# A change to a kernel

A Trainium2 kernel in raw Bass. Each change is traced through the code before it is run; then its result is given, and at the end why.

## The inputs

From the reference program:

~~~python
D_MODEL = 1024
BATCH = 1
SEQ = 256
DEPTH = 1
N_MEM = 256
HEAD_DIM = 64
FOX_HEADS = D_MODEL // HEAD_DIM
FOX_W = FOX_HEADS * HEAD_DIM
SB_HEADS = D_MODEL // HEAD_DIM
SB_W = SB_HEADS * HEAD_DIM
LRU_W = D_MODEL
LRU_BLOCKS = D_MODEL // HEAD_DIM
LRU_BW = LRU_W // LRU_BLOCKS
LRU_CONV = 4
LRU_C = 8.0
MEM_HEADS = 4
MEM_HD = D_MODEL // MEM_HEADS
MEM_W = MEM_HEADS * MEM_HD
N_BRANCH = 4
BRANCH_W = D_MODEL
D_FF = ((8 * D_MODEL // 3 + 255) // 256) * 256
FFN_CONV = 3
Q_BLOCK = 128
EPS = 1e-6
N_IN = 3 * FOX_W + FOX_HEADS + 2 * LRU_W + 3 * SB_W + MEM_W + N_BRANCH * D_MODEL
DEPTH_2 = 2
GRID_W = 64
CTX_LEN = 256
BRANCH_W_2 = 512
NA_HEADS = 8
NA_DH = BRANCH_W_2 // NA_HEADS
NA_WIN_R = 8
NA_WIN_C = 16
DA_HEADS = 4
DA_DH = 64
DA_VD = 2 * DA_DH
DA_QK = DA_HEADS * 2 * DA_DH
GM_GROUPS = 4
GM_CHUNK = 128
GM_GW = BRANCH_W_2 // GM_GROUPS
N_BRANCH_2 = 3
N_EXPERTS = 16
EC_CAPACITY = 2
EXPERT_FF = 1024
ROPE_THETA = 10000.0
ROPE_AXIS = DA_DH // 2
N_MOD = 6
def setup_inputs(seed=0):
    out = dict(first_inputs(seed))
    for name, value in second_inputs(seed + 1).items():
        if name != "x":
            out[name + "_2"] = value
    return out
def setup_inputs(seed=0):
    import zlib
    import numpy as np
    out = dict(_drawn_inputs(seed))
    spreads = {}
    factors = {'attn_norm_g': 5.416,
     'mem_norm_g': 8.0,
     'fox_q_norm_g': 8.0,
     'fox_k_norm_g': 8.0,
     'lru_conv_b': 4.619,
     'lru_b_a': 21.411,
     'lru_b_x': 8.0,
     'mem_q_norm_g': 8.0,
     'mem_k_norm_g': 8.0,
     'b_gate': 8.0,
     'ffn_norm_g': 4.198,
     'ffn_conv_b': 8.0,
     'g_norm1_2': 3.32,
     'g_norm2_2': 4.277,
     'na_rpb_2': 25.742,
     'da_lam_q1_2': 7.172,
     'da_lam_k1_2': 8.0,
     'da_lam_q2_2': 5.335,
     'da_lam_k2_2': 43.196,
     'da_subln_g_2': 25.078,
     'gm_ln_g_2': 5.86,
     'gm_ln_b_2': 8.0,
     'gm_b_s_2': 3.535}
    for name, (base, spread) in spreads.items():
        noise = np.random.default_rng([zlib.crc32(name.encode()), seed]).standard_normal(out[name].shape)
        drawn = base * np.exp(spread * noise) if base else spread * noise
        out[name] = jnp.asarray(drawn.astype(out[name].dtype))
    for name, factor in factors.items():
        out[name] = (out[name] * factor).astype(out[name].dtype)
    return out
~~~

## The kernel

This version passes the check below. Parts that the changes do not touch are left out, as marked.

~~~python
from contextlib import ExitStack, contextmanager
import numpy as np
import concourse.bass as bass
from concourse import mybir
F32 = mybir.dt.float32
F32R = mybir.dt.float32r
ACT = mybir.ActivationFunctionType
ALU = mybir.AluOpType
AX = mybir.AxisListType
P = 128
D = 1024
DC = D // P
T = 256
# ... lines 14 to 18 left out
LAYERS = 2
# ... lines 20 to 24 left out
MODC = 6 * DC
# ... lines 26 to 32 left out
AHEAD = 3
NB = 8
# ... lines 35 to 67 left out
STREAM_WORDS = (6 + 4 + 6 + 6 + 16 + 2 + FC // 2) * TILE + FC * D \
    + LAYERS * ((12 + 8) * TILE + 3 * 2 * (TILE + BC * 512) + (2 + 6 * EXPERTS) * TILE) \
    - sum(AHEAD_NO) * WORDS
N_SLOTS = STREAM_WORDS // WORDS
assert STREAM_WORDS % WORDS == 0
# ... lines 73 to 76 left out
PIECES = STREAM_WORDS // PIECE
# ... lines 78 to 92 stand in the diff
            at += split
            if ada_step(part, slot):
                RAW[at:at + 2] = ADA
# ... lines 96 to 110 stand in the diff
    assert at == PIECES
def expert_at(layer, e, i):
    return EXPERT_PIECES * e + i - 2 * sum(x < (e, i) for x in AHEAD_OF[layer])
_mark()
SPLIT_AT = [p for p in range(PIECES) if RAW[p] == SPLIT]
SPLIT_NO = np.concatenate([[0], np.cumsum(RAW == SPLIT)])
GPS_LOW = np.zeros(PIECES + 64, bool)
def _mark_low():
    split = np.array(SPLIT_AT)
    block = 226
    layer = MIX_PIECES
    for lo, hi in ((24, 40), (88, 152), *((block + l * layer + 12, block + l * layer + 32) for l in range(LAYERS)),
# ... lines 123 to 125 left out
class Cursor:
    def __init__(self, who):
# ... lines 128 to 132 left out
        self.ring = list(range(NB))
        self.turn = 0
        self.uses = [0] * NB
# ... lines 136 to 157 left out
    def set_ring(self, banks):
        while len(self.places) < self.g:
            self.place(len(self.places))
        assert len(self.places) == self.g, (self.who, len(self.places), self.g)
        self.ring, self.turn = list(banks), 0
    def used(self, bank):
        self.place(self.g - 1)
        return sum(b == bank for b, _ in self.places[:self.g])
    def bank(self, g=None):
        return self.place(self.g if g is None else g)[0]
    def bank_use(self, k=0, g=None):
        v = self.place(self.g if g is None else g)[1] + k
        return v if self.i is None else v + self.i * self.banks_per
# ... lines 171 to 176 left out
def build(nc, a, out):
    ctx = ExitStack()
    with ctx:
        sb = lambda name, shape: ctx.enter_context(nc.sbuf_tensor(name, shape, F32))
# ... lines 181 to 194 left out
        MOD = sb("MOD", [P, LAYERS * MODC, 2])
        ada_par = sb("ada_par", [P, LAYERS * MODC + 2 * DC])
        CS = sb("CS", [P, DC, 32])
# ... lines 198 to 230 left out
        bank_full = [sem(f"bank_full{b}") for b in range(NB)]
        bank_free = [sem(f"bank_free{b}") for b in range(NB)]
# ... lines 233 to 295 left out
        ada_load = sem("ada_load")
        cs_zero = sem("cs_zero")
        cs_ready = sem("cs_ready")
# ... lines 299 to 328 left out
        def loop(eng, cur, n, pieces=0, banks=0, steps=None, steps_per=0):
# ... lines 330 to 354 left out
        def split_hi(act, cur):
            no, slot, at = int(SPLIT_NO[cur.s]), cur.s // 2 % R, cur.s % 2 * PIECE
            act.wait_ge(landed[slot], cur.piece_use(cur.s, 1, 16, 2 * R))
            if no >= 4:
                old = SPLIT_AT[no - 4]
                assert cur.i is None or old == cur.s - 4
                act.wait_ge(piece_used[old % 4], cur.piece_use(old, 1))
            nc.scalar.activation(piece_hi[:, no % 4, :], ring[:, slot, at:at + PIECE], ACT.Copy).then_inc(hi_done[no % 4], 1)
            cur.s += 1
        def split_lo(eng, cur):
            no, slot, at = int(SPLIT_NO[cur.s]), cur.s // 2 % R, cur.s % 2 * PIECE
            eng.wait_ge(hi_done[no % 4], cur.split_use(cur.s, 1))
            to, of, hi = ring_lo[:, slot, at:at + PIECE], ring[:, slot, at:at + PIECE], f32(piece_hi[:, no % 4, :])
            if cur.who == "dve":
                nc.vector.tensor_tensor(to, of, hi, ALU.subtract).then_inc(lo_done[no % 4], 1)
            else:
                nc.gpsimd.tensor_tensor(to, of, hi, ALU.subtract).then_inc(lo_done[no % 4], 1)
            cur.s += 1
# ... lines 373 to 393 left out
        def next_piece(eng, cur, n=1):
# ... lines 395 to 414 left out
        def ahead_piece(pe, layer, j, i):
            at = i % 2 * PIECE
            pe.wait_ge(ahead_landed[j], 16 * sum(n > j for n in AHEAD_NO[:layer + 1]))
# ... lines 418 to 433 left out
        def bank_parts(pe, cur, parts, turn=False):
            b = cur.bank()
            if cur.taken_before():
                pe.wait_ge(bank_free[b], cur.bank_use())
# ... lines 438 to 446 left out
        def read_bank(eng, cur, mine, op, piece=False):
            b = cur.bank()
            if mine:
                eng.wait_ge(bank_full[b], cur.bank_use(1))
                if piece:
                    eng.sem_inc(piece_used[cur.p % 4], 1)
                op(ps[:, b, :]).then_inc(bank_free[b], 1)
# ... lines 454 to 456 left out
        def skip_fm(eng, cur, banks, kc=DC):
            for j in range(banks):
                read_bank(eng, cur, False, None, piece=(kc == DC or j % 2 == 1))
        def fm_banks(pe, cur, moving, n, banks, kc=DC, ready=None):
            for c in range(banks):
                b = cur.bank()
                if cur.taken_before():
                    pe.wait_ge(bank_free[b], cur.bank_use())
# ... lines 465 to 478 left out
        def tm_piece(pe, cur, t0, tt, j):
            banks = [cur.bank(cur.g + m) for m in range(tt)]
            hi, lo = piece_of(pe, cur)
            for m in range(tt):
                if j == 0 and cur.bank_use(0, cur.g + m) > 0:
                    pe.wait_ge(bank_free[banks[m]], cur.bank_use(0, cur.g + m))
# ... lines 485 to 498 left out
        def copies(eng, who, cur, dst, banks, n, scale=1.0, func=None, tm=False, first=0):
# ... lines 500 to 547 left out
        def att_pe(pe, cur, at, also=lambda slot: None):
# ... lines 549 to 615 left out
        def att_act(act, cur, steps, at, also=lambda slot: None):
# ... lines 617 to 667 left out
        def att_dve(dve, cur, steps, at, also=lambda slot: None):
# ... lines 669 to 732 left out
        YT = wk(6400 + 6144, 4, DC, T)
# ... lines 734 to 747 left out
        def turn_in_read(eng, who, cur, tiles, col0, behind=None):
# ... lines 749 to 762 left out
        def square_act(act, cur, sq, n, c, *written):
            for g in written:
                act.wait_ge(bank_free[cur.bank(g)], cur.bank_use(1, g))
# ... lines 766 to 775 left out
        def norm_sums_pe(pe, cur, sq, n):
            sq, added = sq
            b, base = cur.bank(), cur.base("norm")
            if cur.taken_before():
                pe.wait_ge(bank_free[b], cur.bank_use())
# ... lines 781 to 792 left out
        def norm_spread_pe(pe, cur, n):
            b = cur.bank()
            if cur.taken_before():
                pe.wait_ge(bank_free[b], cur.bank_use())
# ... lines 797 to 814 left out
        def main_norm_act(act, cur, steps, n, shift=None, split=True, streams=None):
            g = cur.g
            act.wait_ge(bank_free[cur.bank(g)], cur.bank_use(1, g))
# ... lines 818 to 820 left out
            act.wait_ge(bank_full[b], cur.bank_use(1))
            if n > T:
                nc.scalar.activation(RB[:, 0:T], ps[:, b, 0:T], ACT.Copy).then_inc(rb_half, 1)
            nc.scalar.activation(RB[:, n - T:n], ps[:, b, n - T:n], ACT.Copy).then_inc(bank_free[b], 1)
# ... lines 825 to 828 left out
        def norm_product_dve(dve, cur, c, st, gain):
            tok = slice(st * T, (st + 1) * T)
            nc.vector.scalar_tensor_tensor(HF[:, c, tok], XT[:, c, tok], gain(c, st), RB[:, tok], ALU.mult, ALU.mult)                .then_inc(normed, 1)
# ... lines 832 to 840 left out
        def main_norm_dve(dve, cur, steps, n, gain, shift=None, split=True, streams=None, between=lambda: None):
            tiles = n // P
            read_bank(dve, cur, True, lambda bank: nc.vector.tensor_scalar(
                nvar[:, 0:tiles], bank[:, 0:2 * tiles].rearrange("p (m t) -> p m t", t=2)[:, :, 0],
                1.0 / D, EPS, ALU.mult, ALU.add))
            dve.wait_ge(norm_sd, cur.base("sd") + 1)
            nc.vector.reciprocal(nvar[:, 0:tiles], nvar[:, 0:tiles]).then_inc(rstd_ready, 1)
            between()
            b, use = cur.bank(), cur.bank_use(1)
            skip_banks(cur, 1)
            if n > T:
                dve.wait_ge(rb_half, cur.base("rb") + 1)
                cur.add("rb", 1)
            else:
                dve.wait_ge(bank_free[b], use)
            streams = range(streams or n // T)
            for c in range(DC):
                for st in streams:
                    norm_product_dve(dve, cur, c, st, gain)
                    if n > T and c == 0 and st == 0:
                        dve.wait_ge(bank_free[b], use)
                if split and c > 0:
                    for st in streams:
                        norm_low_dve(dve, cur, c - 1, st, shift)
            if split:
                for st in streams:
                    norm_low_dve(dve, cur, DC - 1, st, shift)
            cur.add("sd", 1)
# ... lines 869 to 873 left out
        def norm_ready(pe, cur, n, streams=None):
# ... lines 875 to 879 left out
        def first_banks(pe, cur, moving, n, ready):
            gs, pieces = [cur.g + j for j in range(3)], []
            for g in gs:
                if cur.bank_use(0, g) > 0:
                    pe.wait_ge(bank_free[cur.bank(g)], cur.bank_use(0, g))
# ... lines 885 to 905 left out
        def head_norm_pe(pe, cur, h, ahead=lambda: None, between=lambda: None):
            ahead()
            b = cur.bank()
            pe.wait_ge(bank_free[b], cur.bank_use())
# ... lines 910 to 918 left out
            between()
# ... lines 920 to 928 left out
        def head_norm_act(act, cur, steps, h, after_squares=lambda: None, ahead=lambda: None, between=lambda: None):
            for x, sq, _, _, _ in h["parts"]:
# ... lines 931 to 935 left out
            act.wait_ge(bank_free[cur.bank()], cur.bank_use(1))
            nc.scalar.activation(r, r, ACT.Sqrt).then_inc(norm_sd, 1)
# ... lines 938 to 946 stand in the diff
                for _, _, cols, _, post in h["parts"]:
# ... lines 948 to 960 left out
            between()
            for c in range(h["chunks"]):
                def op(bank, c=c):
                    for x, _, cols, gain, _ in h["parts"]:
                        ins = nc.vector.scalar_tensor_tensor(x[:, c, :], x[:, c, :], gain(c), bank[:, cols.start * P:cols.stop * P],
# ... lines 966 to 971 left out
        mem_norm = head_norm([(KT, T, lambda c: p1("mem_q_g", c % 2), 256 ** -0.5),
                              (YT[:, 3], T, lambda c: p1("mem_k_g", c % 2), 1.0)],
# ... lines 974 to 978 left out
        def v_pe(pe, cur, kv=0):
# ... lines 980 to 998 left out
        def forget_dve(dve, cur, steps):
# ... lines 1000 to 1002 left out
            dve.wait_ge(bank_free[cur.bank(cur.g - 1)], cur.bank_use(1, cur.g - 1))
# ... lines 1004 to 1067 left out
        def fox_act(act, cur, also):
# ... lines 1069 to 1077 left out
            for r in range(HEADS // 2):
# ... lines 1079 to 1085 left out
                nc.scalar.activation(YT[:, 0, r, :], ps[:, 4, 0:T], ACT.Copy).then_inc(att_saved, 1)
# ... lines 1087 to 1183 left out
        def sb_act(act, cur, steps):
# ... lines 1185 to 1191 left out
            def save(r):
                act.wait_ge(sb_y, CREDIT + r + 1)
                nc.scalar.activation(YT[:, 2, r, :], ps[:, 4, 0:T], ACT.Copy).then_inc(sb_saved, 1)
# ... lines 1195 to 1336 left out
        def merge_pe(pe, cur, branches, kc, n, ada=None):
            yh, yl = y_split(kc, n)
            slot = 0
            def two_pieces(moving, kc):
                nonlocal slot
                fm_banks(pe, cur, moving, n, 2 * DC // kc, kc)
                if ada is not None:
                    ada_pe(pe, cur, ada, slot)
                slot += 1
            for i in range(branches):
                for h in range(2):
                    for _ in range(2):
                        two_pieces(in_a()(n), DC)
                    if h == 0:
                        pe.wait_ge(y_lo, cur.base("y") + 1 + i)
                    for _ in range(kc // 4):
                        two_pieces(lambda k: (yh[:, k, :], yl[:, k, :]), kc)
            if ada is not None:
                ada_pe(pe, cur, ada, slot)
            cur.add("y", branches)
# ... lines 1357 to 1364 left out
        def merge_act(act, cur, branches, kc, n, y, bias):
            yh, _ = y_split(kc, n)
            for i in range(branches):
                for h in range(2):
                    act.wait_ge(gate_used, cur.base("merge") + 1 + h + i * 2)
# ... lines 1370 to 1380 left out
                    for j in range(4):
                        read_bank(act, cur, False, None, piece=(kc == DC or j % 2 == 1))
                        if last and j > 0:
                            act.wait_ge(bank_free[cur.bank(cur.g - 2)], cur.bank_use(1, cur.g - 2))
                            mix_hi_act(3 + j, n)
            cur.add("merge", 2 * branches + 1)
        def merge_dve(dve, cur, steps, branches, kc, n, y, ada=None):
            yh, yl = y_split(kc, n)
            slot = 0
            def behind_two():
                nonlocal slot
                if ada is not None:
                    ada_dve(dve, cur, ada, slot)
                slot += 1
            steps(nc.vector.memset(MIXT[:, :, 0:n], 0.0))
            dve.drain().then_inc(gate_used, 1)
            cur.add("merge", 1)
            for i in range(branches):
                dve.wait_ge(y_hi, cur.base("y") + 1 + i)
                nc.vector.tensor_tensor(yl, y[:, i, :, 0:n], f32(yh), ALU.subtract).then_inc(y_lo, 1)
                for h in range(2):
                    for _ in range(2):
                        skip_fm(dve, cur, 2)
                        behind_two()
                    dve.wait_ge(bank_free[cur.bank(cur.g - 1)], cur.bank_use(1, cur.g - 1))
                    for j in range(4):
                        def op(bank, j=j):
                            steps(nc.vector.tensor_tensor(GATE[:, j, 0:n], GATE[:, j, 0:n], bank[:, 0:n], ALU.mult))
                            m = MIXT[:, 4 * h + j, 0:n]
                            return nc.vector.tensor_tensor(m, m, GATE[:, j, 0:n], ALU.add)
                        read_bank(dve, cur, True, op, piece=(kc == DC or j % 2 == 1))
                        if (j + 1) * kc % (2 * DC) == 0:
                            behind_two()
                    dve.drain().then_inc(gate_used, 1)
            if ada is not None:
                ada_dve(dve, cur, ada, slot)
            cur.add("merge", 2 * branches)
            cur.add("y", branches)
# ... lines 1419 to 1421 left out
        def out_act(act, cur, n, sq):
            g = cur.g
            act.wait_ge(bank_free[cur.bank(g - 1)], cur.bank_use(1, g - 1))
# ... lines 1425 to 1430 left out
        def out_dve(dve, cur, n, gain=None):
# ... lines 1432 to 1450 left out
        def up_loop(eng, cur, tile_, steps=None, per=0):
# ... lines 1452 to 1456 left out
        def up_act(act, cur, steps):
            def tile_(n):
                skip_fm(act, cur, 3)
                for j in range(2):
                    act.wait_ge(conv_done, 2 * n + j + 1)
                    f = FH[:, one(2 * n + j), :]
                    nc.scalar.activation(f, f, ACT.Silu).then_inc(silu_done, 1)
                skip_fm(act, cur, 1)
            up_loop(act, cur, tile_)
        def up_dve(dve, cur, steps):
# ... lines 1467 to 1469 left out
            def tile_(n):
# ... lines 1471 to 1475 left out
                for j in range(2):
# ... lines 1477 to 1487 left out
                    dve.wait_ge(bank_full[cur.bank(g)], cur.bank_use(1, g))
# ... lines 1489 to 1506 left out
        def down_read(eng, cur, read, behind=None):
# ... lines 1508 to 1527 left out
        def ada_pe(pe, cur, merge, slot):
            if slot > 0 and ada_step(merge, slot - 1) and ada_step(merge, slot - 1)[2] == DC - 1:
                n = ADA_NO[ada_step(merge, slot - 1)[:2]]
                pe.wait_ge(ada_taken, n + 1)
                pick = ident.rearrange("p (q r) -> p q r", q=4)[:, :, 0:2]
                for c in range(4):
                    last = nc.tensor.matmul(ps[:, 6 + n % 2, 8 * c:8 * c + 8], ROWS[:, c * P:(c + 1) * P], pick, start=True, stop=True)
                last.then_inc(ada_turned, 1)
            if not ada_step(merge, slot):
                return
            layer, g, k = ada_step(merge, slot)
            n = ADA_NO[layer, g]
            if k == 0:
                pe.wait_ge(cs_ready, 1)
                if n >= 2:
                    pe.wait_ge(ada_added, n - 1)
            for q in range(4):
                if q % 2 == 0:
                    piece = raw_piece(pe, cur)
                last = nc.tensor.matmul(ps[32 * q:32 * q + 32, 6 + n % 2, :], CS[:, k, :], piece[:, q % 2 * 512:q % 2 * 512 + 512],
                                        start=(k == 0), stop=(k == DC - 1))
                if (k, q) == (DC - 1, 3):
                    assert cur.p - 1 == ADA_LAST[layer, g]
                    last.then_inc(ada_full, 1)
                elif q % 2 == 1:
                    raw_used(last, cur)
        def ada_dve(dve, cur, merge, slot):
            if slot > 0 and ada_step(merge, slot - 1) and ada_step(merge, slot - 1)[2] == DC - 1:
                layer, g, _ = ada_step(merge, slot - 1)
                n, lo = ADA_NO[layer, g], layer * MODC + 16 * g
                dve.wait_ge(ada_turned, n + 1)
                b = ada_par[:, lo:lo + 16].rearrange("p (q c) -> p c q", q=4).unsqueeze(3).to_broadcast([P, 4, 4, 2])
                mod = MOD[:, lo:lo + 16, :].rearrange("p (q c) s -> p c q s", q=4)
                nc.vector.tensor_tensor(mod, ps[:, 6 + n % 2, 0:32].rearrange("p (c q s) -> p c q s", c=4, q=4), b, ALU.add)\
                    .then_inc(ada_added, 1)
            if ada_step(merge, slot) and ada_step(merge, slot)[2] == DC - 1:
                n = ADA_NO[ada_step(merge, slot)[:2]]
                dve.wait_ge(ada_full, n + 1)
                dve.sem_inc(piece_used[ADA_LAST[ada_step(merge, slot)[:2]] % 4], 1)
# ... lines 1567 to 1572 stand in the diff
            steps(nc.vector.tensor_tensor(gmod[:, :, :], gmod[:, :, :], gb, ALU.mult))
        def proj2_pe(pe, cur, nq, ready):
# ... lines 1575 to 1591 left out
        def wide_piece_pe(pe, cur, tt, part):
            hi, lo = piece_of(pe, cur)
            for m in range(tt):
                g = cur.g + m // 2
                if part == 0 and m % 2 == 0 and cur.bank_use(0, g) > 0:
                    pe.wait_ge(bank_free[cur.bank(g)], cur.bank_use(0, g))
# ... lines 1598 to 1622 left out
        def rope_pe(pe, cur, i, piece_g):
            x, _, _ = qk3(i, T)
            pe.wait_ge(bank_free[cur.bank(piece_g)], cur.bank_use(1, piece_g))
            bank_parts(pe, cur, [(P, 0, T, [(cst("swap"), x[:, i % BC, 0:T])])])
        def rope_dve(dve, cur, steps, i):
            x = qk3(i, T)[0][:, i % BC, 0:T]
            b, use = cur.bank(), cur.bank_use(1)
            read_bank(dve, cur, True, lambda bank: nc.vector.tensor_tensor(ROT, bank[:, 0:T], cst("sin"), ALU.mult))
            steps(nc.vector.tensor_tensor(x, x, cst("cos"), ALU.mult))
            dve.wait_ge(bank_free[b], use)
# ... lines 1633 to 1683 left out
        def lam_dve(dve, cur, steps, lam_init, g):
            dve.wait_ge(bank_free[cur.bank(g)], cur.bank_use(1, g))
# ... lines 1686 to 1693 left out
        GST = wk(18688 + 1536, 4, 8)
# ... lines 1695 to 1705 stand in the diff
                pe.wait_ge(ln_done, cur.base("ln") + m + 1)
                bank_parts(pe, cur, [(P, g * P, P, [(GWS[:, g, :], GV[:, m, g * P:(g + 1) * P])]) for g in range(4)])
            for m in range(tt):
                g = cur.g - tt
                pe.wait_ge(bank_free[cur.bank(g)], cur.bank_use(1, g))
# ... lines 1711 to 1723 left out
        def gmlp_dve(dve, cur, steps, tt, layer, lam_init):
# ... lines 1725 to 1730 left out
            def layer_norm():
# ... lines 1732 to 1734 left out
                for m in range(tt):
                    v = GV[:, m, :]
                    steps(nc.vector.tensor_scalar(v, v, GST[:, m, 6:7], GST[:, m, 7:8], ALU.subtract, ALU.mult))
# ... lines 1738 to 1744 stand in the diff
            cur.add("gelu", tt + 1)
# ... lines 1746 to 1775 left out
        def route_pe(pe, cur, st, ada):
            tt = 2 * st
            wr = p2("w_router", 0, DC * 16).rearrange("p (k e) -> p k e", k=DC)
            step = {-1: 8, 3: 9, 5: 10}
            b = cur.bank()
# ... lines 1781 to 1794 stand in the diff
            def token_rows(i):
                m, h = i // 2, i % 2
                bank_parts(pe, cur, [(P, c * P, P, [(HF[:, 4 * h + c, m * P:(m + 1) * P], ident)])
                                     for c in range(4)], turn=True)
# ... lines 1799 to 1817 stand in the diff
                for c in range(DC):
                    bank_parts(pe, cur, [(P, 0, 512, [(part[:, 2 * s + m, c * P:(c + 1) * P], ONE[:, 2 * s + m, :])
# ... lines 1820 to 1826 stand in the diff
                for half in range(2):
# ... lines 1828 to 1834 stand in the diff
            act.wait_ge(aff_logits, cur.base("route") + 1)
            skip_banks(cur, 1)
            nc.scalar.activation(AFF[:, 0:tt, :], AFF[:, 0:tt, :], ACT.Exp).then_inc(aff_exp, 1)
            for i in range(2 * tt):
# ... lines 1839 to 1843 left out
                if h == 1:
                    act.wait_ge(bank_free[cur.bank(cur.g - 1)], cur.bank_use(1, cur.g - 1))
# ... lines 1846 to 1865 left out
        def route_dve(dve, cur, steps, st, ada):
# ... lines 1867 to 1875 left out
            dve.wait_ge(bank_full[cur.bank(g)], cur.bank_use(1, g))
# ... lines 1877 to 1889 left out
            b, use = cur.bank(), cur.bank_use(1)
            dve.wait_ge(bank_full[b], use)
            row = ps[0:rows, b, 0:T]
            for j in range(CAP // 8):
                steps(nc.vector.max(TOP[0:rows, j, :], row))
                ins = nc.vector.match_replace(LEFT[0:rows, :], TOP[0:rows, j, :], row, -1.0)
                if j == 0:
                    ins.then_inc(bank_free[b], 1)
                    dve.wait_ge(bank_free[b], use)
# ... lines 1899 to 1903 left out
            steps(nc.vector.tensor_tensor_scan(PLACE[0:rows, :], UNIT[0:rows, :], PICK[0:rows, :], 0.0, ALU.mult, ALU.add))
# ... lines 1905 to 1911 stand in the diff
            one_hot = ONE.rearrange("p m (e s) -> p m e s", e=EXPERTS)
            ph = PH.rearrange("p m (e s) -> p m e s", e=EXPERTS)
            for m in range(tt):
                at = place[:, m // 2, m % 2, 0:EXPERTS].unsqueeze(2).to_broadcast([P, EXPERTS, CAP])
                ins = nc.vector.tensor_tensor(one_hot[:, m], slots, at, ALU.is_equal)
            ins.then_inc(onehot, 1)
            dve.wait_ge(onehot, 2 * cur.base("route") + 1)
# ... lines 1919 to 1925 stand in the diff
                        XIN[:, c, :, s, :], bank.rearrange("p (e i) -> p e i", e=EXPERTS)))
            for b in range(NB):
                dve.wait_ge(bank_full[b], cur.used(b))
            for m in range(tt):
                ins = nc.vector.tensor_tensor(ph[:, m], f32(one_hot[:, m]), AFF[:, m, :].unsqueeze(2).to_broadcast([P, EXPERTS, CAP]),
# ... lines 1931 to 1938 stand in the diff
        def halves_pe(pe, cur, layer, e, part, lhs, bank, k):
            i = DC * part + k
# ... lines 1941 to 1957 left out
        def add_group_dve(dve, st, layer, g, chunks, banks, done):
            for j, c in enumerate(chunks):
                dve.wait_ge(moe_back, done + j + 1)
                for s in range(st):
                    tok = slice(s * T, (s + 1) * T)
                    ins = nc.vector.scalar_tensor_tensor(XT[:, c, tok], ps[:, banks[c % 2], tok], MOD[:, layer * MODC + 5 * DC + c, s:s + 1],
# ... lines 1964 to 2008 left out
        def experts_act(act, cur, st, layer):
# ... lines 2010 to 2015 left out
            for e in range(EXPERTS):
# ... lines 2017 to 2021 left out
                nc.scalar.activation(SG, ps[:, 2 * (e % 2), :], ACT.Silu).then_inc(moe_silu, 1)
# ... lines 2023 to 2093 left out
        def _(sp):
# ... lines 2095 to 2128 left out
        def _(pe):
            cur = Cursor("pe")
# ... lines 2131 to 2140 stand in the diff
            cur.set_ring((6, 7))
            fox_pe(pe, cur, lambda i: fm_banks(pe, cur, in_a()(T), T, 1))
            barrier(pe, cur)
            cur.set_ring(range(NB))
            lru_pe(pe, cur)
            barrier(pe, cur)
            cur.set_ring((6, 7))
            sb_pe(pe, cur)
            barrier(pe, cur)
            cur.set_ring(range(NB))
            head_norm_pe(pe, cur, mem_norm, ahead=lambda: v_pe(pe, cur, T), between=lambda: v_pe(pe, cur, T))
            barrier(pe, cur)
# ... lines 2153 to 2159 stand in the diff
            barrier(pe, cur)
# ... lines 2161 to 2168 left out
            for layer in range(LAYERS):
                n = T if layer == LAYERS - 1 else 2 * T
# ... lines 2171 to 2173 left out
                cur.set_ring((6, 7))
# ... lines 2175 to 2184 left out
                cur.set_ring(range(6) if layer == 0 else range(NB))
                gmlp_pe(pe, cur, n // P, layer, 0.0)
                barrier(pe, cur)
                cur.set_ring(range(NB))
                merge_pe(pe, cur, 3, BC, n)
                out_pe(pe, cur, n)
                cur.set_ring(range(6) if layer == 0 else range(NB))
                norm_sums_pe(pe, cur, SQ_MIX, n)
                barrier(pe, cur)
                assert cur.stage == OUT_DONE[layer], cur.stage
                norm_spread_pe(pe, cur, n)
                route_pe(pe, cur, n // T, ada=layer == 0)
                barrier(pe, cur)
                cur.set_ring(range(NB))
# ... lines 2199 to 2208 left out
        @block.scalar
# ... lines 2210 to 2234 stand in the diff
            fox_act(act, cur, lambda i: lru_projection(act, "act", cur, i))
            barrier(act, cur)
            cur.set_ring(range(NB))
# ... lines 2238 to 2240 left out
            cur.set_ring((6, 7))
            sb_act(act, cur, steps)
            barrier(act, cur)
            cur.set_ring(range(NB))
            head_norm_act(act, cur, steps, mem_norm, ahead=lambda: mem_v_read(act, "act", cur, 0),
                          between=lambda: mem_v_read(act, "act", cur, 1))
# ... lines 2247 to 2251 left out
            cur.set_ring(range(6))
            merge_act(act, cur, 4, DC, T, YT, lambda i, c: p1("b_gate", i * DC + c))
            cur.set_ring(range(NB))
# ... lines 2255 to 2264 left out
            for layer in range(LAYERS):
# ... lines 2266 to 2288 left out
                cur.set_ring(range(NB))
# ... lines 2290 to 2292 left out
                cur.set_ring(range(6) if layer == 0 else range(NB))
                barrier(act, cur)
                main_norm_act(act, cur, steps, n, shift=lambda c, s: MOD[:, layer * MODC + 3 * DC + c, s:s + 1], split=False)
# ... lines 2296 to 2298 left out
                cur.set_ring(range(NB))
# ... lines 2300 to 2313 left out
        @block.vector
# ... lines 2315 to 2329 stand in the diff
            barrier(dve, cur)
            cur.set_ring((6, 7))
            fox_dve(dve, cur, steps, lambda i: lru_projection(dve, "dve", cur, i))
            barrier(dve, cur)
            cur.set_ring(range(NB))
# ... lines 2335 to 2337 left out
            cur.set_ring((6, 7))
            sb_dve(dve, cur, steps)
            barrier(dve, cur)
            cur.set_ring(range(NB))
            head_norm_dve(dve, cur, steps, mem_norm, ahead=lambda: mem_v_read(dve, "dve", cur, 0),
                          between=lambda: mem_v_read(dve, "dve", cur, 1))
            barrier(dve, cur)
# ... lines 2345 to 2351 stand in the diff
            main_norm_dve(dve, cur, steps, T, lambda c, s: p1("ffn_g", c))
# ... lines 2353 to 2359 left out
            for layer in range(LAYERS):
                n = T if layer == LAYERS - 1 else 2 * T
                lam_init = 0.8 - 0.6 * float(np.exp(-0.3 * layer))
                gain, shift = lambda c, s: gmod[:, c, s:s + 1], lambda c, s: MOD[:, layer * MODC + c, s:s + 1]
                main_norm_dve(dve, cur, steps, 2 * T, gain, shift=shift)
# ... lines 2365 to 2368 left out
                cur.set_ring((6, 7))
# ... lines 2370 to 2380 left out
                cur.set_ring(range(6) if layer == 0 else range(NB))
# ... lines 2382 to 2384 left out
                cur.set_ring(range(NB))
                merge_dve(dve, cur, steps, 3, BC, n, Y2)
                out_dve(dve, cur, n, gain=lambda c, s: MOD[:, layer * MODC + 2 * DC + c, s:s + 1])
                gmod_dve(dve, steps, "g2", 6 * layer + 4)
                cur.set_ring(range(6) if layer == 0 else range(NB))
# ... lines 2390 to 2396 stand in the diff
                experts_dve(dve, cur, n // T, layer)
                barrier(dve, cur)
                scatter_dve(dve, cur, n // T, layer)
                if layer + 1 < LAYERS:
# ... lines 2401 to 2403 left out
            main_norm_dve(dve, cur, steps, T, lambda c, s: p2("g_final", c), split=False)
# ... lines 2405 to 2408 left out
            assert len(set(ended)) == 1, ended
        @block.gpsimd
# ... lines 2411 to 2420 stand in the diff
            steps(nc.gpsimd.memset(small[:, :], 0.0))
# ... lines 2422 to 2443 left out
            for layer in range(LAYERS):
                n = T if layer == LAYERS - 1 else 2 * T
                assert n_loads == LOADS["par"][layer], (n_loads, layer)
# ... lines 2447 to 2484 left out
def _stream(x):
    parts = []
    ahead = np.zeros((LAYERS, AHEAD_PLACES, P, WORDS), np.float32)
# ... lines 2488 to 2501 left out
    def ada(merge, slot):
        step = ada_step(merge, slot)
        if step:
            l, g, k = step
            put(_rows(x["w_ada_2"][l][128 * k:128 * k + 128, 2048 * g:2048 * g + 2048]))
# ... lines 2507 to 2512 stand in the diff
    fm(w_in, f0 + 2 * D, f0 + 4 * D)
# ... lines 2514 to 2517 left out
    for n in range(4):
        for h in range(2):
# ... lines 2520 to 2526 stand in the diff
        fm(x["w_up"][0], FF + j * 256, FF + (j + 1) * 256)
    fm(x["w_down"][0], 0, D)
    for l in range(LAYERS):
        w = x["w_in_2"][l]
        for at, f in ((0, fm), (4, fm), (1, tm), (5, fm), (2, fm), (3, wide), (7, wide), (6, wide)):
# ... lines 2532 to 2538 stand in the diff
                for j in range(2):
                    fm(w, lo + 256 * j, lo + 256 * j + 256)
                fm(x["w_branch_2"][l, n], h * 512, h * 512 + 512)
# ... lines 2542 to 2548 stand in the diff
                for t in range(w.shape[1] // WORDS):
# ... lines 2550 to 2554 left out
    assert sum(w.shape[1] for w in parts) == STREAM_WORDS, (sum(w.shape[1] for w in parts), STREAM_WORDS)
    stream = np.zeros((N_SLOTS, P, WORDS), np.float32)
    at = 0
# ... lines 2558 to 2659 left out
~~~

## The check

Each version is built for the chip and then run in the instruction-level simulator with its race detector on. The run must end, and the outputs must be finite and agree with the reference within bounds. A version can fail by a data race, a semaphore race, a deadlock, NaN or inf, wrong values, a read of memory that it has not written, or a refusal by the build. The simulator fills memory that was never written with NaN and refuses most reads of bytes that still belong to an earlier tile.

## Change 1, to the kernel above

~~~diff
--- before.py
+++ after.py
@@ -78,15 +78,19 @@
 BLOCK_PIECES = ((6 + 4 + 6 + 6 + 16 + 2 + FC // 2) * TILE + FC * D) // PIECE
 MERGE_PIECES = 3 * 2 * (TILE + BC * 512) // PIECE + 2 * TILE // PIECE
 MIX_PIECES = (8 * TILE + 3 * 2 * (TILE + BC * 512) + 2 * TILE) // PIECE
-ADA_GROUPS = {0: ((0, 0), (0, 1), (0, 2)), 1: ((1, 0), (1, 1), (1, 2))}
-ADA_NO = {group: n for n, group in enumerate(ADA_GROUPS[0] + ADA_GROUPS[1])}
+ADA_GROUPS = {"start": ((0, 0),), "merge": ((0, 1), (0, 2)), "layer": ((1, 0), (1, 1), (1, 2))}
+ADA_NO = {group: n for n, group in enumerate(ADA_GROUPS["start"] + ADA_GROUPS["merge"] + ADA_GROUPS["layer"])}
 RAW = np.zeros(PIECES + 64, int)
 RAW[PIECES:] = EXPERT
 ADA_LAST = {}
 def ada_step(part, slot):
+    if part == "merge":
+        if slot % 2:
+            return None
+        slot //= 2
     return (*ADA_GROUPS[part][slot // DC], slot % DC) if slot < DC * len(ADA_GROUPS[part]) else None
 def _mark():
-    at = 22 * 4
+    at = 0
     def steps(part, slots, split):
         nonlocal at
         for slot in slots:
@@ -96,15 +100,17 @@
                 at += 2
                 if ada_step(part, slot)[2] == DC - 1:
                     ADA_LAST[ada_step(part, slot)[:2]] = at - 1
-    steps(0, range(32), 2)
+    steps("start", range(DC), 0)
+    at += 22 * 4
+    steps("merge", range(32), 2)
     at += BLOCK_PIECES - 22 * 4 - 64
     for layer in range(LAYERS):
         at += MIX_PIECES - MERGE_PIECES
         if layer == 0:
-            steps(1, range(DC), 0)
+            steps("layer", range(DC), 0)
         at += MERGE_PIECES
         if layer == 0:
-            steps(1, range(DC, 3 * DC), 0)
+            steps("layer", range(DC, 3 * DC), 0)
         EXPERTS_AT.append(at)
         RAW[at:at + EXPERTS_PIECES[layer]] = EXPERT
         at += EXPERTS_PIECES[layer]
@@ -938,9 +944,6 @@
             skip_banks(cur, 1)
             between()
             skip_banks(cur, h["chunks"])
-        def qk_written(eng, cur, behind=0):
-            for g in (cur.g - behind - 2, cur.g - behind - 1):
-                eng.wait_ge(bank_free[cur.bank(g)], cur.bank_use(1, g))
         def head_norm_dve(dve, cur, steps, h, ahead=lambda: None, between=lambda: None):
             ahead()
             def means(bank):
@@ -1567,6 +1570,9 @@
                 if n > 0:
                     dve.wait_ge(ada_turned, n)
                 nc.vector.tensor_copy(ROWS[:, :], ps[:, 6 + n % 2, :]).then_inc(ada_taken, 1)
+        def past_ada(cur, part, slots):
+            cur.p = cur.s = sum(2 for slot in range(slots) if ada_step(part, slot))
+            assert not RAW[cur.p]
         def gmod_dve(dve, steps, g, which):
             gb = p2(g, 0, DC).unsqueeze(2).to_broadcast([P, DC, 2])
             steps(nc.vector.tensor_scalar(gmod[:, :, :], MOD[:, which * DC:(which + 1) * DC, :], 1.0, None, ALU.add))
@@ -1695,11 +1701,11 @@
         def gmlp_pe(pe, cur, tt, layer, lam_init):
             if layer == 0:
                 for slot in range(4):
-                    ada_pe(pe, cur, 1, slot)
+                    ada_pe(pe, cur, "layer", slot)
             def behind_sums():
                 if layer == 0:
                     for slot in range(4, DC):
-                        ada_pe(pe, cur, 1, slot)
+                        ada_pe(pe, cur, "layer", slot)
             head_norm_pe(pe, cur, da_norm(tt * P, lam_init), between=behind_sums)
             pe.wait_ge(loads, 16 * LOADS["ln"][layer])
             for m in range(tt):
@@ -1738,7 +1744,7 @@
                     steps(nc.vector.tensor_tensor(v, v, GLN[:, 0, :], ALU.mult))
                     nc.vector.tensor_tensor(v, v, GLN[:, 1, :], ALU.add).then_inc(ln_done, 1)
                 if layer == 0:
-                    ada_dve(dve, cur, 1, DC - 1)
+                    ada_dve(dve, cur, "layer", DC - 1)
             head_norm_dve(dve, cur, steps, da_norm(tt * P, lam_init), between=layer_norm)
             split_ahead(dve, cur)
             dve.wait_ge(gelu_done, cur.base("gelu") + tt + 1)
@@ -1781,14 +1787,14 @@
             if cur.taken_before():
                 pe.wait_ge(bank_free[b], cur.bank_use())
             if ada:
-                ada_pe(pe, cur, 1, step[-1])
+                ada_pe(pe, cur, "layer", step[-1])
             for k in range(DC):
                 pe.wait_ge(hf_done, cur.base("hf") + st * (k + 1))
                 for m in range(tt):
                     last = nc.tensor.matmul(ps[:, b, 16 * m:16 * m + 16], HF[:, k, m * P:(m + 1) * P], wr[:, k, :],
                                             start=(k == 0 and m == 0), stop=(k == DC - 1 and m == tt - 1))
                 if ada and k in step:
-                    ada_pe(pe, cur, 1, step[k])
+                    ada_pe(pe, cur, "layer", step[k])
             last.then_inc(bank_full[b], 1)
             cur.g += 1
             cur.add("hf", st * DC)
@@ -1799,19 +1805,19 @@
             for i in range(ROWS_FIRST):
                 token_rows(i)
             if ada:
-                ada_pe(pe, cur, 1, 11)
+                ada_pe(pe, cur, "layer", 11)
             pe.wait_ge(affinities, cur.base("route") + 1)
             bank_parts(pe, cur, [(64, m * P, P, [(AFFW[:, m, :], ident)]) for m in range(2)], turn=True)
             for i in range(ROWS_FIRST, 2 * tt):
                 token_rows(i)
             if ada:
                 for slot in range(12, 16):
-                    ada_pe(pe, cur, 1, slot)
+                    ada_pe(pe, cur, "layer", slot)
             pe.wait_ge(placed, cur.base("route") + 1)
             bank_parts(pe, cur, [(P, m * 64, 64, [(PLACE[0:64, m * P:(m + 1) * P], ident[0:64, 0:64])]) for m in range(2)], turn=True)
             if ada:
                 for slot in range(16, 18):
-                    ada_pe(pe, cur, 1, slot)
+                    ada_pe(pe, cur, "layer", slot)
             pe.wait_ge(onehot, 2 * cur.base("route") + 1)
             for s in range(st):
                 pe.wait_ge(h2_lo, cur.base("h2") + 2 * s + 2)
@@ -1820,7 +1826,7 @@
                                                       for m in range(2) for part in (H2_HI, H2_LO)])])
                     at = DC * s + c
                     if ada and at % 2 == 1 and at < 12:
-                        ada_pe(pe, cur, 1, 18 + at // 2)
+                        ada_pe(pe, cur, "layer", 18 + at // 2)
             cur.add("h2", tt)
             pe.wait_ge(onehot, 2 * cur.base("route") + 2)
             for s in range(st):
@@ -1828,7 +1834,7 @@
                     bank_parts(pe, cur, [(P, g_ * T + m * P, P, [(PH[:, 2 * s + m, (2 * half + g_) * P:(2 * half + g_ + 1) * P], ident)])
                                          for g_ in range(2) for m in range(2)], turn=True)
             if ada:
-                ada_pe(pe, cur, 1, 24)
+                ada_pe(pe, cur, "layer", 24)
             cur.add("route", 1)
         def route_act(act, cur, steps, st):
             tt = 2 * st
@@ -1905,7 +1911,7 @@
             steps(nc.vector.tensor_tensor(PLACE[0:rows, :], PLACE[0:rows, :], PICK[0:rows, :], ALU.mult))
             nc.vector.tensor_scalar(PLACE[0:rows, :], PLACE[0:rows, :], -1.0, None, ALU.add).then_inc(placed, 1)
             if ada:
-                ada_dve(dve, cur, 1, 15)
+                ada_dve(dve, cur, "layer", 15)
             dve.wait_ge(bank_full[cur.bank()], cur.bank_use(1))
             place = ps[:, cur.bank(), 0:P].rearrange("p (m s e) -> p s m e", m=2, s=2)
             slots = cst("slots").unsqueeze(1).to_broadcast([P, EXPERTS, CAP])
@@ -1919,7 +1925,7 @@
             dve.sem_inc(bank_free[cur.bank()], 1)
             skip_banks(cur, 1)
             if ada:
-                ada_dve(dve, cur, 1, 16)
+                ada_dve(dve, cur, "layer", 16)
             for s in range(st):
                 for c in range(DC):
                     read_bank(dve, cur, c % 2 == 1, lambda bank, s=s, c=c: nc.vector.tensor_copy(
@@ -1931,8 +1937,8 @@
                                               ALU.mult)
             ins.then_inc(onehot, 1)
             if ada:
-                ada_dve(dve, cur, 1, 23)
-                ada_dve(dve, cur, 1, 24)
+                ada_dve(dve, cur, "layer", 23)
+                ada_dve(dve, cur, "layer", 24)
             skip_banks(cur, 2 * st)
             cur.add("route", 1)
         ROWS_E = 2 * CAP
@@ -2131,10 +2137,20 @@
             pe.wait_ge(first_loads, 16 * 3)
             turn_in_pe(pe, cur, XIN_TM, range(4))
             pe.wait_ge(const_load, 16)
+            pe.wait_ge(bank_free[6], cur.used(6))
+            cur.set_ring(range(6))
+            for slot in range(2):
+                ada_pe(pe, cur, "start", slot)
             norm_sums_pe(pe, cur, SQ_TURN, 2 * T)
+            for slot in range(2, 4):
+                ada_pe(pe, cur, "start", slot)
             barrier(pe, cur)
             norm_spread_pe(pe, cur, 2 * T)
+            for slot in range(4, DC):
+                ada_pe(pe, cur, "start", slot)
             qk_pe(pe, cur, ready=norm_ready(pe, cur, 2 * T, streams=1))
+            ada_pe(pe, cur, "start", DC)
+            cur.set_ring(range(NB))
             forget_pe(pe, cur)
             head_norm_pe(pe, cur, fox_norm, ahead=lambda: v_pe(pe, cur), between=lambda: v_pe(pe, cur))
             barrier(pe, cur)
@@ -2153,7 +2169,7 @@
             att_pe(pe, cur, mem_att)
             barrier(pe, cur)
             cur.set_ring(range(6))
-            merge_pe(pe, cur, 4, DC, T, ada=0)
+            merge_pe(pe, cur, 4, DC, T, ada="merge")
             cur.set_ring(range(NB))
             out_pe(pe, cur, T)
             norm_sums_pe(pe, cur, SQ_OUT, T)
@@ -2210,25 +2226,30 @@
         def _(act):
             cur = Cursor("act")
             steps = Steps(act, act_step)
+            past_ada(cur, "start", DC)
+            act.wait_ge(cs_zero, 1)
+            act.wait_ge(ada_load, 16)
+            nc.scalar.activation(CS[:, :, 0:2], ada_par[:, LAYERS * MODC:].rearrange("p (k s) -> p k s", k=DC), ACT.Silu)\
+                .then_inc(cs_ready, 1)
             turn_in_read(act, "act", cur, range(4), 0, behind=lambda c: square_act(act, cur, SQ_TURN, 2 * T, c - 1, c - 1) if c else None)
             square_act(act, cur, SQ_TURN, 2 * T, DC - 1, DC - 1)
+            cur.set_ring(range(6))
             steps(nc.scalar.activation(idle[:, 0:1], XT[:, 0, 0:1], ACT.Copy, scale=0.0))
-            for _ in range(AHEAD):
-                split_hi(act, cur)
             table(steps, ACT.Sqrt)
             barrier(act, cur)
             main_norm_act(act, cur, steps, 2 * T, streams=1)
+            for _ in range(AHEAD):
+                split_hi(act, cur)
             qk_read(act, "act", cur, beside=lambda c: norm_hi_act(act, cur, c, 1, None, True))
+            written = [(cur.bank(g), cur.bank_use(1, g)) for g in (cur.g - 2, cur.g - 1)]
+            cur.set_ring(range(NB))
             skip_banks(cur, 1)
-            qk_written(act, cur, 1)
+            for bank, use in written:
+                act.wait_ge(bank_free[bank], use)
             act.wait_ge(bank_full[cur.bank(cur.g - 1)], cur.bank_use(1, cur.g - 1))
             act.wait_ge(x_lo, cur.base("x"))
             head_norm_act(act, cur, steps, fox_norm, after_squares=lambda: forget_act(act, cur, steps),
                           ahead=lambda: v_read(act, "act", cur, 0), between=lambda: v_read(act, "act", cur, 1))
-            act.wait_ge(cs_zero, 1)
-            act.wait_ge(ada_load, 16)
-            nc.scalar.activation(CS[:, :, 0:2], ada_par[:, LAYERS * MODC:].rearrange("p (k s) -> p k s", k=DC), ACT.Silu)\
-                .then_inc(cs_ready, 1)
             table(steps, ACT.Exp)
             barrier(act, cur)
             cur.set_ring((6, 7))
@@ -2315,15 +2336,19 @@
         def _(dve):
             cur = Cursor("dve")
             steps = Steps(dve, dve_step)
+            past_ada(cur, "start", DC)
             turn_in_read(dve, "dve", cur, range(4), 0)
+            cur.set_ring(range(6))
             barrier(dve, cur)
-            def first_lows():
-                for _ in range(AHEAD):
-                    split_lo(dve, cur)
             gain = lambda c, s: p1("attn_g" if s == 0 else "mem_g", c)
-            main_norm_dve(dve, cur, steps, 2 * T, gain, streams=1, between=first_lows)
+            main_norm_dve(dve, cur, steps, 2 * T, gain, streams=1)
+            for _ in range(AHEAD):
+                split_lo(dve, cur)
+            ada_dve(dve, cur, "start", DC - 1)
             qk_read(dve, "dve", cur, beside=lambda c: second_chunk_dve(dve, cur, c, gain, None))
             second_chunk_dve(dve, cur, DC, gain, None)
+            ada_dve(dve, cur, "start", DC)
+            cur.set_ring(range(NB))
             forget_dve(dve, cur, steps)
             head_norm_dve(dve, cur, steps, fox_norm, ahead=lambda: v_read(dve, "dve", cur, 0),
                           between=lambda: v_read(dve, "dve", cur, 1))
@@ -2345,7 +2370,7 @@
             att_dve(dve, cur, steps, mem_att)
             barrier(dve, cur)
             cur.set_ring(range(6))
-            merge_dve(dve, cur, steps, 4, DC, T, YT, ada=0)
+            merge_dve(dve, cur, steps, 4, DC, T, YT, ada="merge")
             cur.set_ring(range(NB))
             out_dve(dve, cur, T)
             barrier(dve, cur)
@@ -2390,7 +2415,7 @@
                 barrier(dve, cur)
                 main_norm_dve(dve, cur, steps, n, lambda c, s: gmod[:, c, s:s + 1], split=False)
                 if layer == 0:
-                    ada_dve(dve, cur, 1, 8)
+                    ada_dve(dve, cur, "layer", 8)
                 route_dve(dve, cur, steps, n // T, ada=layer == 0)
                 barrier(dve, cur)
                 cur.set_ring(range(NB))
@@ -2411,10 +2436,11 @@
         def _(pool):
             cur = Cursor("pool")
             steps = Steps(pool, pool_step)
+            past_ada(cur, "start", DC)
+            nc.gpsimd.memset(CS[:, :, :], 0.0).then_inc(cs_zero, 1)
+            pool.dma_start(ada_par[:, :], a["ada_par"]).then_inc(ada_load, 16)
             for signal in looped:
                 pool.sem_inc(signal, CREDIT)
-            nc.gpsimd.memset(CS[:, :, :], 0.0).then_inc(cs_zero, 1)
-            pool.dma_start(ada_par[:, :], a["ada_par"]).then_inc(ada_load, 16)
             pool.dma_start(par[:, 0:N_PAR1], a["par1"]).then_inc(loads, 16)
             pool.wait_ge(loads, 16 * LOADS["start"])
             pool.wait_ge(const_load, 16)
@@ -2507,6 +2533,8 @@
     w_in = x["w_in"][0]
     f0 = 3 * D + HEADS
     g0 = f0 + 6 * D
+    for slot in range(DC):
+        ada("start", slot)
     fm(w_in, 0, 2 * D)
     tm(w_in, 2 * D, 3 * D)
     fm(w_in, f0, f0 + 2 * D)
@@ -2520,7 +2548,7 @@
             for j, w, at in ((0, w_in, g0 + n * D), (1, w_in, g0 + n * D), (2, x["w_branch"][0, n], 0), (3, x["w_branch"][0, n], 0)):
                 at += h * 512 + j % 2 * 256
                 fm(w, at, at + 256)
-                ada(0, 8 * n + 4 * h + j)
+                ada("merge", 8 * n + 4 * h + j)
     fm(x["w_out"][0], 0, D)
     for j in range(FC // 2):
         fm(x["w_up"][0], j * 256, (j + 1) * 256)
@@ -2532,7 +2560,7 @@
             f(w, at * BW, (at + 1) * BW)
         if l == 0:
             for slot in range(DC):
-                ada(1, slot)
+                ada("layer", slot)
         for n in range(3):
             for h in range(2):
                 lo = 8 * BW + n * D + h * 512
@@ -2542,7 +2570,7 @@
         fm(x["w_out_2"][l], 0, D)
         if l == 0:
             for slot in range(DC, 3 * DC):
-                ada(1, slot)
+                ada("layer", slot)
         for e in range(EXPERTS):
             for i, name in enumerate(("w_e1_2", "w_e3_2", "w_e2_2")):
                 w = _rows(x[name][l, e]).reshape(P, -1)
~~~

### Trace

1. The hunks, in order.
- `ADA_GROUPS`/`ADA_NO`: part 0 becomes "start" (group 0) and "merge" (groups 1, 2); part 1 becomes "layer" (groups 3, 4, 5). Banks are `6 + n % 2`.
- `ada_step`: "merge" gives a step only on even slots.
- `_mark`: 16 raw pieces at the front; the merge layout changes.
- `qk_written` is removed and `past_ada` added.
- `gmlp_*`, `route_*`: only the part name changes.
- PE start: ring of six banks, ada slots 0..8 around the first norm and qk, on bank 6, `CS`, `ROWS`.
- ACT: the `CS` Silu moves to the front; the three ahead splits follow the norm.
- DVE: the same split move, and `ada_dve` twice.
- Pool: memset and `ada_par` load come before the credits.
- `_stream`: host order to match.

2. Do the stream and the marks agree? From `at += 22 * 4`, a TILE is 4 pieces. "start" takes 8 × 2 = 16 pieces, so the block begins at 16 and the merge at 16 + 88 = 104. The merge holds 32 × 2 split pieces and 16 × 2 raw ones. Ada totals 16 + 32 + 48 = 96 pieces, which is `LAYERS * 12 * TILE`. `_stream` puts eight start steps first, then `ada("merge", 8 * n + 4 * h + j)` after each pair. `past_ada` sets p = s = 16 and `RAW[16]` is 0. The layouts agree and `assert at == PIECES` can hold.

3. Are the `CS` operands ready? Pool `memset(CS)...cs_zero`, the DMA to `ada_load`, ACT waits for both and writes with `cs_ready`, and PE waits `cs_ready` at k == 0. DVE reads `ada_par` only after `ada_turned`, which lies behind that chain. `ident` lies behind `first_loads`. This access is ordered.

4. Is bank 6 free for group 0? The turn-in uses eight banks, so `cur.used(6)` is 1 and `pe.wait_ge(bank_free[6], 1)` covers its reader. Slots 0..7 accumulate there while the ring is banks 0..5: sums on 0, spread on 1, sixteen qk banks from 2, ending at 5. `ada_dve("start", 7)` waits `ada_full` 1 and copies to `ROWS`; PE slot 8 waits `ada_taken` 1, then transposes into bank 6. DVE reads it after `ada_turned` 1. After the ring reset, forget takes bank 0; bank 6 comes several banks later. The exact bank count of `v_pe` is left out; the DVE read precedes the head norm's DVE work in program order. Nothing printed shows a conflict.

5. Does `set_ring` assert? PE calls `used(6)`, which places up to g - 1. ACT's `written` looks only at past g and is taken before the reset, naming the same two qk banks that `qk_written(act, cur, 1)` named. The diff holds no other caller of that helper.

6. Can the start hang? DVE runs main norm, three `split_lo` (pieces 16, 17, 18), then waits `ada_full`. PE reaches slot 7 after `norm_spread_pe`, needing `rstd_ready`, raw pieces and `cs_ready`. Piece 15 is released by DVE after the splits, and piece 18 sits in slot 9, so only a ring of two slots or fewer would lock. R is left out.

7. Can piece 19 increment `piece_used[3]` before DVE does so for piece 15? Piece 19 is split number 3. Its low part is not among the three ahead, so DVE makes it after `ada_dve("start", 7)`, and PE cannot finish it before then. Ordered.

8. Group turnover in the merge: group 1 has k = 7 at slot 14 and turns at slot 15; group 2 starts at slot 16, waits `ada_added` 1, finishes at slot 30 and turns at slot 31. The trailing call with slot 32 finds `ada_step("merge", 31)` None. DVE calls `behind_two` at j = 1 and 3, four per half, 32 in all. The counts match.

9. Who increments each `piece_used[p % 4]` in the merge? Split pieces are released by the bank's reader, `eng.sem_inc(piece_used[cur.p % 4], 1)`; raw ones by PE through `raw_used(last, cur)`, the last of a group by DVE. Before the change every slot was split, split, raw, raw from piece 88, so residues 0 and 1 were always split and 2 and 3 always raw. Now an even slot takes 4 pieces and an odd one 2:
- slot 0: split 104, 105, raw 106, 107
- slot 1: split 108, 109
- slot 2: split 110, 111, raw 112, 113
- slot 3: split 114, 115
- slot 4: split 116, 117, raw 118, 119.

Residues 2 and 3 now carry 114, 115 (a reader) followed by 118, 119 (PE).

10. Does anything put the reader's increment for 114 before PE's for 118? Pieces 114 and 115 are the j = 2, 3 branch banks, read by DVE with `read_bank(dve, cur, True, op, piece=...)`. PE goes on to slot 4. It needs split pieces 116, 117, split numbers 96 and 97. On `piece_used`, `split_hi` waits only for `SPLIT_AT[no - 4]`, numbers 92 and 93, pieces 110 and 111. Numbers 94 and 95 are exactly 114 and 115 and are not required. ACT only passes those banks with `read_bank(act, cur, False, ...)`.

11. Is there a bank wait instead? With six banks, slots 0..4 use g0..g9; g8 and g9 fall on banks 2 and 3, whose former readers are ACT's gate reads g2, g3. DVE's reads of g6, g7 (banks 0, 1) are not awaited until g12. In the merge the raw matmuls wait for their ada bank only at k = 0 with n >= 2. If DVE makes the low parts three ahead, 97 could lie behind 94, but 95 is still open. So PE may complete raw 118, 119 while DVE has not released 115, and possibly not 114.

12. What does a waiter see? Piece 115 is occurrence 115 // 4 + 1 = 29 of residue 3. Any wait for 29 can be met by DVE's increment for 115 or by PE's for 119. `split_hi` for number 99 waits `piece_used[115 % 4]` for this use, and the stream loader must wait for its slot too. The same recurs each six pieces: 109 against 113, and around every half.

13. Does it do data damage? PE finishes 114 and 115 before it finishes 118, so overwritten bytes would mostly be dead. The fault is in the semaphore's meaning, not the values. The bodies of `raw_piece` and `raw_used` are left out; a wait inside on the previous piece of the residue would close it, and none is printed.

14. Do the older mixed places share this? The layer's raw blocks sit in `gmlp_pe` and behind the barrier before `route_pe`; the latter barrier is printed and separates readers from PE's increments. The merge has no barrier between slots.

15. Weighing: start-up is sound on the printed lines; its riskiest access is bank 6, closed by `pe.wait_ge(bank_free[6], cur.used(6))`. The merge lets PE and the bank readers increment one `piece_used` residue unordered. The forecast is a semaphore race in the first merge, with a pass left open if the unseen raw-piece helpers hold an ordering wait.

Verdict before the run: it fails with a semaphore race (chance of passing: 34 in 100).

### Result

The version failed with a semaphore race.

~~~text
SemaphoreRace: PE (I-3104) increments semaphore 113:piece_used1 from 28 to 29 and is not ordered after SP (I-22398)'s wait for it >= 28, which can be met by Activation (I-15757) (incremented it to 28) and also by this update: on hardware the wait may pass after either.
~~~

## Trying a fix

Steps 9 to 12 found this fault; step 12 names 109 against 113. On `piece_used1`, Activation's 28 releases 109 and PE's 29 releases raw 113, so SP's wait for 28 may pass after either. PE needs the residue's previous release before each merge raw piece, which preserves the even-slot spacing.

~~~diff
--- before.py
+++ after.py
@@ -1547,4 +1547,6 @@
             for q in range(4):
                 if q % 2 == 0:
+                    if merge == "merge":
+                        pe.wait_ge(piece_used[cur.p % 4], cur.piece_use(cur.p - 4, 1))
                     piece = raw_piece(pe, cur)
                 last = nc.tensor.matmul(ps[32 * q:32 * q + 32, 6 + n % 2, :], CS[:, k, :], piece[:, q % 2 * 512:q % 2 * 512 + 512],
~~~

PE's raw release for piece p now follows the release for p - 4, so 112 and 113 follow 108 and 109, and 118 and 119 follow 114 and 115. The reverse step, raw to split, already follows PE's order or `ada_taken`. The awaited readers need only banks PE has filled. A deadlock stays possible if a reader's splits ahead need a ring slot behind the waiting raw piece; R is left out. A hidden later fault is the other risk, but a pass is likelier. Chance of passing: 77 in 100.

The patched version passed the check.

The pass confirms that the missing order was in the merge; the patched version was not run on a chip. The patch cures the fault and keeps the even-slot spacing. It gives up PE's freedom to start raw matmuls while a reader's release is pending, and in slot 0 it repeats what the barrier gave. The forecast's "need only banks PE has filled" is false: DVE also waits for `y_hi` and ACT's gate read.

## Why change 1 failed

An increment that a wait did not count is safe when it is ordered after that wait or after the increments that the wait counted. The message shows that this one was ordered after neither. Before the change, residues 0 and 1 were always split and 2 and 3 raw while the ada slots lasted. The later slots were all split, and a reader's release there follows the last raw ones through PE's own order, or through `ada_taken` where DVE released the raw piece.

Harm on a chip is unlikely (not run). The Trainium skill's TensorE page says matmuls complete in program order, so PE's release of the raw piece implies that the earlier split piece has been read.

The trace in hindsight. The forecast was right. Steps 9 to 12 decided it; step 12 lists the reported pair, though it leads with 115 and 119. Step 9 is false in "every slot was split, split, raw, raw" and "2 and 3 always raw": before the change only slots 0 to 23 of 32 carried raw pieces (three groups of 8), and slots 24 to 31 held split ones alone. The result settles the doubt about the unseen raw helpers in step 13: they held no wait that orders this pair. Steps 4 and 6 rested partly on left-out lines (`v_pe`, R). The patched version keeps the start-up changes and the even-slot merge, so both pass the same check.

To carry over. When pieces released by different engines are re-interleaved and their semaphore is chosen by index modulo some number, list which engine releases each residue in turn. At every change of releaser, find what orders the new increment after the increments that an earlier wait counts, or after that wait itself.
